# A change to a kernel

A Trainium2 kernel in Tile. Each change is traced through the code before it is run; then its result is given, and at the end why.

## The inputs

From the reference program:

~~~python
D_MODEL = 1024
BATCH = 1
SEQ = 256
DEPTH = 2
CHUNK = 64
N_MEM = 256
ROPE_THETA = 10000.0
LN_EPS = 1e-5
POOL_GROUPS = 4
POOL_GROUP_DIM = 128
POOL_WINDOWS = (2, 4, 8, 16)
POOL_WIDTH = POOL_GROUPS * POOL_GROUP_DIM
ATT_HEADS = 8
ATT_HEAD_DIM = 64
ATT_WIDTH = ATT_HEADS * ATT_HEAD_DIM
IDX_HEADS = 8
IDX_HEAD_DIM = 64
TOPK_MAX = 256
Q_BLOCK = 128
MEM_HEADS = 4
MEM_HEAD_DIM = 128
MEM_WIDTH = MEM_HEADS * MEM_HEAD_DIM
N_BRANCH = 3
BRANCH_WIDTH = 512
IN_WIDTHS = (POOL_WIDTH, ATT_WIDTH, ATT_WIDTH, ATT_WIDTH, IDX_HEADS * IDX_HEAD_DIM,
             IDX_HEAD_DIM, IDX_HEADS, MEM_WIDTH, N_BRANCH * D_MODEL)
D_IN = sum(IN_WIDTHS)
N_EXPERTS = 16
N_GROUPS = 4
EXPERTS_PER_GROUP = N_EXPERTS // N_GROUPS
TOP_K_EXPERTS = 2
GROUP_SCORE_TOPK = 2
D_EXPERT = 512
MOE_BLOCK = 128
DN_ALPHA = (2 * DEPTH) ** 0.25
DN_BETA = (8 * DEPTH) ** -0.25
kernel_name = 'hybrid_pool_dsa_mem_moe_deepnorm'
_drawn_inputs = setup_inputs
def setup_inputs(seed: int = 0) -> dict:
    key = jax.random.key(seed)
    ks = jax.random.split(key, 20)
    f32 = jnp.float32
    nrm = lambda k, shape, scale: jax.random.normal(k, shape, f32) * scale
    return {
        'x': nrm(ks[0], (BATCH, SEQ, D_MODEL), 1.0),
        'mem': nrm(ks[1], (BATCH, N_MEM, D_MODEL), 1.0),
        'positions': jnp.broadcast_to(jnp.arange(SEQ, dtype=jnp.int32)[None], (BATCH, SEQ)),
        'w_in': nrm(ks[2], (DEPTH, D_MODEL, D_IN), D_MODEL ** -0.5),
        'b_in': nrm(ks[3], (DEPTH, D_IN), 0.02),
        'pool_w': nrm(ks[4], (DEPTH, POOL_GROUPS, POOL_GROUP_DIM, POOL_GROUP_DIM), POOL_GROUP_DIM ** -0.5),
        'pool_scale': 1.0 + nrm(ks[5], (DEPTH, POOL_WIDTH), 0.02),
        'w_mem_kv': nrm(ks[6], (DEPTH, D_MODEL, 2 * MEM_WIDTH), D_MODEL ** -0.5),
        'w_br': nrm(ks[7], (DEPTH, N_BRANCH, BRANCH_WIDTH, D_MODEL), DN_BETA * BRANCH_WIDTH ** -0.5),
        'w_out': nrm(ks[8], (DEPTH, D_MODEL, D_MODEL), DN_BETA * D_MODEL ** -0.5),
        'ln1_g': 1.0 + nrm(ks[9], (DEPTH, D_MODEL), 0.02),
        'ln1_b': nrm(ks[10], (DEPTH, D_MODEL), 0.02),
        'w_router': nrm(ks[11], (D_MODEL, N_EXPERTS), D_MODEL ** -0.5),
        'router_bias': nrm(ks[12], (N_EXPERTS,), 0.01),
        'w1': nrm(ks[13], (DEPTH, N_EXPERTS, D_MODEL, D_EXPERT), D_MODEL ** -0.5),
        'w3': nrm(ks[14], (DEPTH, N_EXPERTS, D_MODEL, D_EXPERT), D_MODEL ** -0.5),
        'w2': nrm(ks[15], (DEPTH, N_EXPERTS, D_EXPERT, D_MODEL), DN_BETA * D_EXPERT ** -0.5),
        'ln2_g': 1.0 + nrm(ks[16], (DEPTH, D_MODEL), 0.02),
        'ln2_b': nrm(ks[17], (DEPTH, D_MODEL), 0.02),
    }
def setup_inputs(seed=0):
    import zlib
    import numpy as np
    out = dict(_drawn_inputs(seed))
    spreads = {}
    factors = {'b_in': 3.962, 'pool_scale': 6.046}
    for name, (base, spread) in spreads.items():
        noise = np.random.default_rng([zlib.crc32(name.encode()), seed]).standard_normal(out[name].shape)
        drawn = base * np.exp(spread * noise) if base else spread * noise
        out[name] = __import__('jax').numpy.asarray(drawn.astype(out[name].dtype))
    for name, factor in factors.items():
        out[name] = (out[name] * factor).astype(out[name].dtype)
    return out
~~~

## The kernel

This version passes the check below. Parts that the changes do not touch are left out, as marked.

~~~python
import math
from contextlib import ExitStack
import numpy as np
import concourse.bacc as _bacc
import concourse.bass as bass
import concourse.tile as tile
from concourse import mybir
from concourse.bass_utils import run_bass_kernel_spmd
F32 = mybir.dt.float32
F32R = mybir.dt.float32r
BF = mybir.dt.bfloat16
I32 = mybir.dt.int32
U32 = mybir.dt.uint32
AF = mybir.ActivationFunctionType
OP = mybir.AluOpType
AX = mybir.AxisListType
PSUM = bass.MemoryType.PSUM
D = 1024
T = 256
NL = 2
NE = 16
CAP = 64
ALPHA = float((2 * NL) ** 0.25)
EPS = 1e-5
WINDOWS = (2, 4, 8, 16)
LOOK = 2
BACK = 2.0
POLL = 2
GLIM = 2.6
VLIM = 1.0
TOL = 0.0
HOOK = None
C_ID, C_RK, C_I4, C_SGN, C_INVF, C_N = 0, 128, 192, 196, 197, 198
P_BC, P_PS, P_LN, P_RB, P_N = 0, 90, 98, 162, 178
L_WR, L_FIX, L_ONE, L_TRI, L_N = 0, 128, 192, 320, 448
B_IQ, B_Q, B_K, B_MQ, B_U, B_G, B_IKW, NB = 0, 4, 8, 12, 16, 20, 44, 45
class Clock:
    WAIT = 0.15
    SAME = {"P": 0.0, "V": 0.12, "A": 0.12, "G": 0.12}
    def __init__(self):
        self.c = {e: 0.0 for e in "PVAG"}
        self.w, self.r, self.banks, self.psum = {}, {}, {}, set()
    @staticmethod
    def _key(a):
        ap = a.ap
        lo = a.offset % ap[0][0]
        return a.tensor.name, lo, lo + sum((c - 1) * st for st, c in ap[1:]) + 1
    @staticmethod
    def _size(a):
        n = 1
        for _, c in a.ap[1:]:
            n *= c
        return n
    def when(self, a, e):
        n, lo, hi = self._key(a)
        return max([t + (self.WAIT if by != e else self.SAME[e]) for l, h, t, by in self.w.get(n, ()) if l < hi and lo < h], default=0.0)
    def now(self, e):
        return max(self.c[e], self.c["P"])
    def alloc(self, tag, bufs, t):
        b = self.banks.setdefault(tag, [None] * bufs)
        old = b[-bufs]
        n = t.tensor.name
        b.append(n)
        self.psum.add(n)
        self.w[n] = [(0, 1 << 20, self.r.get(old, 0.0), "")]
        return t
    def bank(self, tag, k):
        b = self.banks.get(tag)
        if b is None:
            return 0.0
        bufs = {"pj": 2, "at": 4, "tr": 2}[tag]
        return max(self.r.get(b[len(b) - bufs + i], 0.0) for i in range(k))
# ... lines 73 to 89 left out
    def add(self, e, outs, ins, kind):
        t = self.c[e]
        for a in ins + outs:
            t = max(t, self.when(a, e))
        t += self.cost(e, outs, ins, kind)
        self.c[e] = t
        for a in ins:
            n = a.tensor.name
            self.r[n] = max(self.r.get(n, 0.0), t)
        for a in outs:
            n, lo, hi = self._key(a)
            self.w[n] = [x for x in self.w.get(n, ()) if not (lo <= x[0] and x[1] <= hi)] + [(lo, hi, t, e)]
class Engine:
    def __init__(self, eng, key, clock):
        self.eng, self.key, self.clock = eng, key, clock
    def __getattr__(self, kind):
        f = getattr(self.eng, kind)
        def call(*args, **kw):
            aps = [a for a in args if hasattr(a, "tensor")]
            outs = [kw[k] for k in ("out", "accum_out") if k in kw]
            if "out" not in kw:
                outs.insert(0, aps.pop(0))
            ins = aps + [v for k, v in kw.items() if k not in ("out", "accum_out") and hasattr(v, "tensor")]
            self.clock.add(self.key, outs, ins, kind)
            r = f(*args, **kw)
            if HOOK is not None:
                HOOK(r, self.key, self.clock.c[self.key], outs[0].tensor.name)
            return r
        return call
def body(tc, out, xT, xtok, memT, pos, cst, par, lay, pw, vb, lnr, wi, wik, wm, wb, wo, w1, w3, w2):
# ... lines 120 to 122 left out
    V, S, G, PE = (Engine(e, k, clk) for e, k in ((nc.vector, "V"), (nc.scalar, "A"), (nc.gpsimd, "G"), (nc.tensor, "P")))
    ctx.enter_context(tc.manual_schedule())
    cp = ctx.enter_context(tc.tile_pool(name="cp", bufs=1))
    slots = ctx.enter_context(tc.tile_pool(name="slots", bufs=1))
    sm = ctx.enter_context(tc.tile_pool(name="sm", bufs=2))
    ps = ctx.enter_context(tc.tile_pool(name="ps", bufs=2, space=PSUM))
    def pj(name):
        return clk.alloc("pj", 2, ps.tile([128, 512], F32, name=name, tag="pj", bufs=2))
    def at(name):
        return clk.alloc("at", 4, ps.tile([128, 512], F32, name=name, tag="at", bufs=4))
    def tr(name):
        return clk.alloc("tr", 2, ps.tile([128, 512], F32, name=name, tag="tr", bufs=2))
    NH = 24
    fl_ = [f"H{i}" for i in range(NH)]
    held = {}
    stream = []
    live = {}
    nxt = [0]
    limit = [0]
    def take(name, shape, dt=F32):
        assert fl_, (name, sorted(held))
        h = fl_.pop(0)
        held[name] = h
        return slots.tile(shape, dt, name=name, tag=h)
    def again(slot, name, shape, dt=F32):
        return slots.tile(shape, dt, name=name, tag=held[slot])
    def pump():
        while nxt[0] < len(stream) and fl_ and len(live) < limit[0]:
            key, shape, src = stream[nxt[0]]
            t = take("ck_" + "_".join(map(str, key)), shape)
            if key == (NL - 1, "w2", NE // 2 - 1, 3):
                for n in range(2):
                    nc.sync.dma_start(t[:, 4 * n:4 * n + 4], src[:, 4 * n:4 * n + 4])
            else:
                nc.sync.dma_start(t, src)
            live[key] = t
            nxt[0] += 1
    def free(*names):
        for n in names:
            fl_.append(held.pop(n))
        pump()
    def ring(n):
        limit[0] = n
        pump()
    def get(*key):
        return live[key]
    def done(*key):
        live.pop(key)
        free("ck_" + "_".join(map(str, key)))
    def done_as(name, *key):
        live.pop(key)
        held[name] = held.pop("ck_" + "_".join(map(str, key)))
    def plan(l):
        def add(key, src, c):
            stream.append(((l,) + key, [128, src.shape[-1] // c, c], src.rearrange("p (k c) -> p k c", c=c)))
# ... lines 178 to 180 left out
        for nm in order:
# ... lines 182 to 204 left out
    C = cp.tile([128, C_N], F32, name="C")
    P = cp.tile([128, P_N], F32, name="P")
    xt = cp.tile([128, 2, D], F32, name="xt")
    ident = C[:, C_ID:C_ID + 128]
    tri = cp.tile([128, 128], BF, name="tri")
    ones = cp.tile([128, 128], BF, name="ones")
    half = cp.tile([128, 2], F32, name="half")
    gs8 = cp.tile([128, 2, 8], F32, name="gs8")
    Z = {}
    def bc1(a, n):
        return a.rearrange("p (o k) -> p o k", o=1).broadcast_to([128, n, a.shape[-1]])
    def bcl(a, n):
        return a.rearrange("p (k o) -> p k o", o=1).broadcast_to([128, a.shape[-1], n])
    def bias(l, b):
        return P[:, P_BC + l * NB + b:P_BC + l * NB + b + 1]
    def ln_col(l, w, k):
        o = P_LN + (l * 4 + w) * 8 + k
        return P[:, o:o + 1]
# ... lines 223 to 241 left out
    def chain(g):
        chains.append([g, None])
    def flag(*names):
        return False, lambda: all(n in flags for n in names)
    def rdy(*aps, bank=None, n=1, e="P"):
        return True, lambda: (all(clk.when(a, e) <= clk.now(e) + (e != "P") * TOL for a in aps)
                              and (bank is None or clk.bank(bank, n) + clk.WAIT <= clk.now(e)))
    deferred = []
    def run_deferred():
        while deferred:
            deferred.pop(0)()
    def unit(view, a, b, fn):
        queue.append((first.pop() if first else split(view, a, b), fn))
        run_deferred()
        if len(queue) > LOOK:
            step()
    def step():
        (h, lo), fn = queue.pop(0)
        fn(h, lo)
        run_chains()
    def flush():
        while queue:
            run_deferred()
            step()
        run_deferred()
    def settle(upto=None):
        while chains and upto not in flags:
            n = len(chains), clk.c["P"]
            run_chains()
            if (len(chains), clk.c["P"]) == n:
                k = [c[1] for c in chains]
                run_chains(True)
                if k == [c[1] for c in chains]:
                    assert queue
                    flush()
    def split_x(raw, nm):
        hi = take(nm + "_h", [128, 8, 256], F32R)
        lo = take(nm + "_l", [128, 8, 256], F32R)
        for q in range(4):
            qs = slice(2 * q, 2 * q + 2)
            S.copy(hi[:, qs], raw[:, qs])
            V.tensor_tensor(lo[:, qs], raw[:, qs], hi[:, qs].bitcast(F32), op=OP.subtract)
        return hi, lo
    nsplit = [0]
    nmm = [0]
    def split(view, a, b):
        t = again(f"sp{nsplit[0] % 3}", "wsp", [128, 2, 1024], F32R)
        hi = t[:, 0, 0:a * b].rearrange("p (a b) -> p a b", b=b)
        lo = t[:, 1, 0:a * b].rearrange("p (a b) -> p a b", b=b)
        S.copy(hi, view)
        nsplit[0] += 1
        fast = clk.c["G"] + 2.3 < clk.c["P"] + GLIM and clk.c["V"] > clk.c["P"] + VLIM
        (G if fast else V).tensor_tensor(lo, view, hi.bitcast(F32), op=OP.subtract)
        return hi, lo
    def mm3(p, ah, al, bh, bl, first, last):
        PE.matmul(p, ah, bh, start=first, stop=False)
        PE.matmul(p, ah, bl, start=False, stop=False)
        PE.matmul(p, al, bh, start=False, stop=last)
        nmm[0] += 1
        if not last and nmm[0] % POLL == 0:
            run_chains()
    def unit_cm(l, nm, i, c, x, evac, m=128, last=False):
        ck = get(l, nm, i)
        def fn(h, lo):
            p = pj(nm)[0:m, 0:256]
            for k in range(8):
                mm3(p, h[:, k], lo[:, k], x[0][:, k], x[1][:, k], k == 0, k == 7)
            evac(p)
        unit(ck[:, :, c * m:(c + 1) * m], 8, m, fn)
        if last:
            done(l, nm, i)
    def units_cm4(l, nm, x, evac, which=(0, 1)):
        for i in which:
            for c in range(2):
                def ev(p, b=2 * i + c):
                    evac(b, p)
                    if b == 3:
                        flags[nm] = 1
                unit_cm(l, nm, i, c, x, ev, last=c == 1)
    def units_tm(l, nm, x, evac):
        for hf in range(2):
# ... lines 323 to 340 left out
    def swaps(s, t):
        for a, b in ((0, 32), (32, 0), (64, 96), (96, 64)):
            if a < 64:
                S.copy(s[a:a + 32], t[b:b + 32])
            else:
                V.tensor_copy(s[a:a + 32], t[b:b + 32])
                yield
    def rotate(t, s, nb):
        G.tensor_tensor(s, s, bc1(Z["sin"], nb), op=OP.mult)
        V.tensor_tensor(t, t, bc1(Z["cos"], nb), op=OP.mult)
        yield rdy(s, e="V")
        V.tensor_tensor(t, t, s, op=OP.add)
    def rstd_of(mv, meanwhile=None):
        ve = sm.tile([128, 2], F32, name="ve", tag="ve")
        y = sm.tile([128, 2], F32, name="yn", tag="yn")
        z = sm.tile([128, 2], F32, name="zn", tag="zn")
# ... lines 357 to 361 left out
        V.tensor_tensor(z, y, y, op=OP.mult)
        V.tensor_tensor(z, z, ve, op=OP.mult)
        V.scalar_tensor_tensor(y, z, 1.5, y, op0=OP.add, op1=OP.mult)
        return y
    def load_gb(l, w):
        gb = take("gb", [128, 2, D])
        o = (l * 4 + w) * D
        nc.gpsimd.dma_start(gb, bass.AP(tensor=lnr.tensor, offset=lnr.offset + o, ap=[[0, 128], [D, 2], [1, D]]))
        return gb
    def row_pairs(nm, lhs, rhs, i):
        K = 128 * (i + 1)
        done_ = {}
        def box(h):
            if h % 4 == 0:
                for d in range(2):
                    done_[h + d] = at(nm).rearrange("p (a k) -> p a k", k=256)
                for hh in range(h, h + 4):
                    r = slice((hh % 2) * 64, (hh % 2) * 64 + 64)
                    PE.matmul(done_[h + hh % 2][:, (hh - h) // 2, 0:K], lhs[r, hh // 2, i * 128:(i + 1) * 128], rhs(r, hh),
                              start=True, stop=True)
            return done_[h]
        return box
    def spread(l, w, hf):
        p = tr("ln")
        for kk in range(4):
            PE.transpose(p[:, kk * 128:(kk + 1) * 128], ln_col(l, w, 4 * hf + kk).broadcast_to([128, 128]), ident)
        return p
    def warm(n):
        p = at("warm")
        for i in range(n):
            PE.matmul(p.rearrange("p (a b) -> p a b", b=128)[:, 0:2], ones, bc1(ones, 2), start=True, stop=True)
# ... lines 393 to 432 left out
    def begin_layer(l):
        if l:
            for i in range(3):
                held[f"sp{i}"] = fl_.pop(0)
        return {"mkv": take("mkv", [128, 2, 4, 256])}
    def begin_aux():
        for a in ("aux", "aux2", "aux3"):
            Z[a] = take(a, [128, 2048])
# ... lines 441 to 444 left out
    for hf in range(2):
# ... lines 446 to 448 left out
    live[key] = ck
# ... lines 450 to 459 left out
    rc = cp.tile([128, 2], F32, name="rc")
# ... lines 461 to 472 left out
    for hf in range(2):
# ... lines 474 to 480 left out
    X = {"x": x0}
# ... lines 482 to 497 left out
    def mk_units(l, mem, mkv, which=(0, 1)):
        units_cm4(l, "mk", mem, lambda c, p: S.copy(mkv[:, 0, c], p), which)
    for l in range(NL):
        E = ahead
        def mem_units():
            mem = E["mem"]
            mkv = E["mkv"]
            if l == 0:
                mk_units(l, mem, mkv)
            mvv = mkv[:, 1].rearrange("p (i a) t -> p i (a t)", i=2)
            units_tm(l, "mv", mem, lambda i, hf, p: S.copy(mvv[:, i, hf * 256:(hf + 1) * 256], p))
# ... lines 509 to 525 left out
        iw = sm.tile([128, 2, 8], F32, name="iw", tag="iw", bufs=1)
        bmask = [aux[:, 512 + 256 * i:768 + 256 * i] for i in range(2)]
        def c_index():
# ... lines 529 to 547 left out
            for i in range(2):
                K = 128 * (i + 1)
# ... lines 550 to 569 left out
                for r in range(8):
                    m8 = sm.tile([128, 8], F32, name="m8", tag="m8")
# ... lines 572 to 590 left out
        def c_att():
# ... lines 592 to 594 left out
            for i in range(2):
                K = 128 * (i + 1)
                nk = i + 1
                mx = sm.tile([128, 8], F32, name="mx", tag="mx")
                nm = sm.tile([128, 8], F32, name="nm", tag="nm")
                su = sm.tile([128, 8], F32, name="su", tag="su")
# ... lines 601 to 650 left out
        def c_mem():
# ... lines 652 to 660 left out
            for i in range(2):
                ts_ = slice(i * 128, (i + 1) * 128)
                mx = sm.tile([128, 4], F32, name="mmx", tag="mmx")
                nm = sm.tile([128, 4], F32, name="mnm", tag="mnm")
                su = sm.tile([128, 4], F32, name="msu", tag="msu")
# ... lines 666 to 739 left out
        wc = sm.tile([128, 32], F32, name="wc", tag="wc", bufs=1)
# ... lines 741 to 757 left out
        def ev_bias(t, b0):
            return lambda c, p: S.activation(t[:, c], p, AF.Identity, bias=bias(l, b0 + c))
        units_cm4(l, "iq", x, ev_bias(iq, B_IQ))
        def ev(p):
            S.activation(ikw, p, AF.Identity, bias=bias(l, B_IKW)[0:72])
            flags["ikw"] = 1
# ... lines 764 to 784 left out
        def gate(n, c):
            b = 3 * c + n
            return gt[b // 8][:, b % 8]
# ... lines 788 to 808 left out
                    def ev(p, n=n, c=2 * cp_ + c):
                        raw = "att" not in flags or "memo" not in flags
                        S.activation(gate(n, c), p, AF.Identity if raw else AF.Sigmoid, bias=bias(l, B_G + 8 * n + c))
                        if raw:
                            raws.append(3 * c + n)
# ... lines 814 to 816 left out
        def begin_wb():
            free("x_h", "x_l", "aux", "aux3")
            mg.append(take("mg_0", [128, 2, 4, 256], F32R))
            ring(13)
# ... lines 821 to 824 left out
            def wb_mm(h, lo, n, k0):
                p = (pj("wb") if n < 2 else tr("wb"))[:, 0:256]
                for k in range(4):
                    mm3(p, h[:, k0 + k], lo[:, k0 + k], brs[n][:, 0, k], brs[n][:, 1, k], k == 0, k == 3)
                return p
# ... lines 830 to 853 left out
                def fin():
                    h, lo = mg[c // 4][:, 0, c % 4], mg[c // 4][:, 1, c % 4]
                    S.copy(h, m)
                    V.tensor_tensor(lo, m, h.bitcast(F32), op=OP.subtract)
# ... lines 858 to 861 left out
        st = sm.tile([128, 2, 4, 6], F32, name="st", tag="st")
# ... lines 863 to 915 left out
        mv = sm.tile([128, 2, 2], F32, name="mvar", tag="mvar")
        for i in range(2):
            V.bn_aggr(mv[:, i], st[:, i])
        nm = sm.tile([128, 2], F32, name="nmean", tag="mnm")
        nb = sm.tile([128, 2], F32, name="nb", tag="msu")
        lt = sm.tile([128, 2, 16], F32, name="lt", tag="r_lt", bufs=1)
        def centred():
            V.tensor_scalar(nm, mv[:, :, 0], -1.0, None, op0=OP.mult)
            for i in range(2):
                V.scalar_tensor_tensor(lt[:, i], wc[:, 0:16], nm[:, i:i + 1], lg[i], op0=OP.mult, op1=OP.add)
# ... lines 926 to 928 left out
        def rt(shape, name, dt=F32):
            return sm.tile(shape, dt, name=name, tag="r_" + name, bufs=1)
# ... lines 931 to 933 left out
        V.tensor_tensor(nb, nm, y, op=OP.mult)
# ... lines 935 to 973 left out
        V.tensor_scalar(mb, val, float(np.float32(2.0e38)), None, op0=OP.is_equal)
# ... lines 975 to 977 left out
        PE.matmul(rk[:, 16:32], tri, mb[:, 1], start=False, stop=True)
        PE.matmul(rk[:, 32:48], ones, mb[:, 0], start=True, stop=False)
        PE.matmul(rk[:, 32:48], ones, mb[:, 1], start=False, stop=True)
        rkv = rk[:, 0:48].rearrange("p (i e) -> p i e", e=16)
        rkm = rt([128, 2, 16], "rkm")
        V.scalar_tensor_tensor(rkm, mb, -1024.0, rkv[:, 0:2], op0=OP.mult, op1=OP.add)
        XG = [take("xg", [128, 8, 256])]
        gsl = rt([128, 8], "gsl")
        Gt = rt([128, 2, 16], "Gt")
        Go = rt([128, 2, 16], "Go")
        fl = rt([1, 1], "fl", I32)
        PT, PQ = {}, {}
        ppt = []
        def slot():
            if not ppt:
                t = again("ppt", "ppt", [128, 4, 2, 256], F32R)
                ppt.extend(t[:, i] for i in range(4))
            ppt.append(ppt.pop(0))
            return ppt[-1]
        def onehot(qd):
            if qd == 0:
                Pq = sm.tile([128, 2, 256], F32R, name="Pq", tag="pq", bufs=1)
            else:
                Pq = slot()
            PQ[qd] = Pq
            for i in range(2):
                V.tensor_tensor(Pq[:, i].rearrange("p (e r) -> p e r", r=64), bc1(C[:, C_RK:C_RK + 64], 4),
                                bcl(rkm[:, i, 4 * qd:4 * qd + 4], 64), op=OP.is_equal)
        def gather(qd, c0=0, c1=8):
            Pq = PQ[qd]
            if qd == 1:
                XG[0] = again("xg", "xg", [128, 8, 256])
            xg = XG[0]
            for c in range(c0, c1):
                o = (tr("gx") if c % 2 == 0 else pj("gx"))[:, 0:256]
                for i in range(2):
                    for hl in range(2):
                        PE.matmul(o, nh[hl][:, i, c * 128:(c + 1) * 128], Pq[:, i],
                                  start=i == 0 and hl == 0, stop=i == 1 and hl == 1)
                if (c < 4 if qd == 0 else c % 2 == 0):
                    S.activation(xg[:, c], o, AF.Identity, bias=ln_col(l, 1, c), scale=ln_col(l, 0, c))
                else:
                    V.tensor_scalar(xg[:, c], o, ln_col(l, 0, c), ln_col(l, 1, c), op0=OP.mult, op1=OP.add)
        def gates_moe():
            tmp = rt([128, 2, 16], "tmp")
            V.tensor_tensor(tmp, mb, sco, op=OP.mult)
            ws = rt([128, 2], "ws")
            V.tensor_reduce(ws, tmp, axis=AX.X, op=OP.add)
            V.reciprocal(ws, ws)
            V.tensor_tensor(Gt, tmp, bcl(ws, 16), op=OP.mult)
            V.scalar_tensor_tensor(Go, rkv[:, 0:2], float(CAP), Gt, op0=OP.is_ge, op1=OP.mult)
            cm = rt([128, 1], "cm")
            V.tensor_reduce(cm, rkv[:, 2], axis=AX.X, op=OP.max)
            V.tensor_scalar(fl, cm[0:1], float(CAP), None, op0=OP.is_gt)
        def placement(qd):
            Pq = PQ.pop(qd)
            p = tr("gs")
            for jj in range(2):
                for i in range(2):
                    PE.matmul(p[:, jj * 16:(jj + 1) * 16], Pq[:, i, jj * 128:(jj + 1) * 128].bitcast(F32), Gt[:, i],
                              start=i == 0, stop=i == 1)
            for jj in range(2):
                j = 2 * qd + jj
                V.tensor_copy(gsl[0:64, j:j + 1], p[0:64, jj * 16 + 2 * j:jj * 16 + 2 * j + 1])
                V.tensor_copy(gsl[64:128, j:j + 1], p[64:128, jj * 16 + 2 * j + 1:jj * 16 + 2 * j + 2])
            p = tr("pt")
            for jj in range(2):
                for i in range(2):
                    PE.transpose(p[:, jj * 256 + i * 128:jj * 256 + (i + 1) * 128],
                                 Pq[:, i, jj * 128:(jj + 1) * 128].bitcast(F32), ident)
            t = slot()
            V.tensor_copy(t, p.rearrange("p (j t) -> p j t", t=256))
            PT[qd] = t
        def overflow():
            v_ = nc.values_load(fl[0:1, 0:1], min_val=0, max_val=1)
            with tc.If(v_ > 0):
                xo = again("xg", "xo", [128, 8, 256])
                for k in range(8):
                    p = tr("oxt")
                    for i in range(2):
                        PE.matmul(p[:, i * 128:(i + 1) * 128], nh[0][:, i, k * 128:(k + 1) * 128].bitcast(F32),
                                  ident, start=True, stop=False)
                        PE.matmul(p[:, i * 128:(i + 1) * 128], nh[1][:, i, k * 128:(k + 1) * 128].bitcast(F32),
                                  ident, start=False, stop=True)
                    V.tensor_scalar(xo[:, k], p[:, 0:256], ln_col(l, 0, k), ln_col(l, 1, k), op0=OP.mult, op1=OP.add)
                for e in range(NE):
                    yo = [at("yo") for _ in range(4)]
                    for f in range(4):
                        wt = again("yt", "wt", [128, 2, 8, 128])
                        fs = slice(f * 128, (f + 1) * 128)
                        j, a = e // 2, e % 2
                        for i, w in enumerate((w1, w3)):
                            nc.sync.dma_start(wt[:, i].rearrange("p (q k) c -> p q k c", k=2),
                                              w[l, j].rearrange("p (q e k c) -> p q e k c", q=4, e=2, k=2)[:, :, a, :, fs])
                        ph = [pj("oh1"), pj("oh3")]
                        for w in range(2):
                            for k in range(8):
                                PE.matmul(ph[w][:, 0:256], wt[:, w, k], xo[:, k], start=k == 0, stop=k == 7)
                        w2t = again("yt", "w2t", [128, 1280])
                        ht = w2t[:, 1024:1280]
                        S.activation(ht, ph[0][:, 0:256], AF.Silu)
                        V.tensor_tensor(ht, ht, ph[1][:, 0:256], op=OP.mult)
                        o = 2048 * f + 1024 * a
                        parts = [(0, o, 1024)]
                        if j == NE // 2 - 1:
                            parts = [(0, 2048 * (f // 2) + 1024 * a + 512 * (f % 2), 512)]
                            if l + 1 < NL:
                                parts += [(256 * q, 2048 * q + 1024 * a + 256 * f, 256) for q in (2, 3)]
                            else:
                                parts += [(512, 4096 + 1024 * a + 256 * f, 256)]
                                parts += [(768 + 128 * n, 6144 + 1024 * n + 512 * a + 128 * f, 128) for n in range(2)]
                        for d, o, n in parts:
                            nc.sync.dma_start(w2t[:, d:d + n], w2[l, j, :, o:o + n])
                        for i in range(2):
                            for hf in range(2):
                                PE.matmul(yo[2 * i + hf], ht[:, i * 128:(i + 1) * 128], w2t[:, hf * 512:(hf + 1) * 512],
                                          start=f == 0, stop=f == 3)
                    for i in range(2):
                        for hf in range(2):
                            xs = xt[:, i, hf * 512:(hf + 1) * 512]
                            V.scalar_tensor_tensor(xs, yo[2 * i + hf], Go[:, i, e:e + 1], xs, op0=OP.mult, op1=OP.add)
        st2 = sm.tile([128, 2, 4, 6], F32, name="st2", tag="st")
        def combine_part(j, yt, a, b, bank=tr):
            for i in range(2):
                p = bank("cb")[:, 0:b - a]
                sel = PT[j // 2][:, j % 2, i * 128:(i + 1) * 128]
                if l + 1 == NL and j == NE // 2 - 1:
                    PE.matmul(p, sel.bitcast(F32), yt[:, 0, a:b].bitcast(F32), start=True, stop=True)
                else:
                    for hl in range(2):
                        PE.matmul(p, sel, yt[:, hl, a:b], start=hl == 0, stop=hl == 1)
                xs = xt[:, i, a:b]
                if j == 0:
                    V.scalar_tensor_tensor(xs, xs, ALPHA, p, op0=OP.mult, op1=OP.add)
                else:
                    V.tensor_tensor(xs, xs, p, op=OP.add)
        def combine(j, yt):
            for hf in range(2):
                combine_part(j, yt, hf * 512, hf * 512 + 512)
        def stats(a, b):
            for q in range(a // 256, b // 256):
                for i in range(2):
                    V.bn_stats(st2[:, i, q], xt[:, i, q * 256:q * 256 + 256])
        def early_mem(j):
            return j == NE // 2 - 1 and l + 1 < NL
        onehot(0)
        for i in range(2):
            V.tensor_scalar(xt[:, i, 512:], xt[:, i, 512:], mv[:, i, 0:1], y[:, i:i + 1], op0=OP.subtract, op1=OP.mult)
            V.tensor_tensor(nh[1][:, i, 512:], xt[:, i, 512:], nh[0][:, i, 512:].bitcast(F32), op=OP.subtract)
        gather(0, 0, 4)
        free("aux2")
        ring(NH if l + 1 == NL else NH - 3)
        prev = None
        for j in range(NE // 2):
# ... lines 1132 to 1145 left out
            for nm in ("w1", "w3"):
# ... lines 1147 to 1151 left out
                for q in range(4):
                    for kk in range(2):
                        k = 2 * q + kk
                        for a in range(2):
                            o = jj * 128 + a * 64
                            PE.matmul(p[a * 64:(a + 1) * 64], XG[0][:, k, o:o + 64], get(l, nm, j, q)[:, 2 * a + kk],
                                      start=k == 0, stop=k == 7)
                    if j == 0 and q == 3:
                        done_as("hs" if nm == "w1" else "ppt", l, nm, j, q)
                    else:
                        done(l, nm, j, q)
                    if early and nm == "w3" and q % 2:
                        step()
                    if j == 0 and nm == "w1" and q == 1:
                        gather(0, 4, 8)
                        gates_moe()
                hp[nm] = p
                if nm == "w1":
                    hs = again("hs", "hs", [128, 4, 512])
                    S.activation(hs[:, 0], p, AF.Silu)
            V.tensor_tensor(hs[:, 1], hs[:, 0], hp["w3"], op=OP.mult)
            if prev is not None:
                combine_part(*prev, 0, 512)
            else:
                placement(0)
            def affine(hf):
                g_, b_ = spread(l, 0, hf), spread(l, 1, hf)
                for i in range(2):
                    xs = xt[:, i, hf * 512:hf * 512 + 512]
                    V.tensor_tensor(xs, xs, g_, op=OP.mult)
                    V.tensor_tensor(xs, xs, b_, op=OP.add)
            def rest():
                if jj == 0 and j:
                    placement(qd)
                if j == 0:
                    onehot(1)
                    affine(0)
                if prev is not None:
                    combine_part(*prev, 512, 1024, at)
                if j == 1:
                    overflow()
                if jj == 1 and qd < 3:
                    gather(qd + 1)
                    if qd < 2:
                        onehot(qd + 2)
            if early:
                rest()
            if j == NE // 2 - 1:
                free("xg")
                if early:
                    begin_aux()
# ... lines 1203 to 1205 left out
                    mk_units(l + 1, mem_hl, ahead["mkv"], (1,))
            p = at("ht")
            for f in range(4):
                PE.transpose(p[:, f * 128:(f + 1) * 128], hs[:, 1, f * 128:(f + 1) * 128], ident)
            S.copy(hs[:, 2], p)
            if not early:
                rest()
            hT = hs[:, 2].rearrange("p (f s) -> p f s", s=128)
            if j == NE // 2 - 1:
                yt = take("yt7", [128, 2, D], F32R)
            if j == 0:
                ring(NH if l + 1 == NL else NH - 6)
            def scaled(p, a, b):
                if tail:
                    S.activation(yt[:, 0, a:b].bitcast(F32), p, AF.Copy, scale=gsl[:, j:j + 1])
                    return
                S.activation(yt[:, 0, a:b], p, AF.Copy, scale=gsl[:, j:j + 1])
                V.scalar_tensor_tensor(yt[:, 1, a:b], p, gsl[:, j:j + 1], yt[:, 0, a:b].bitcast(F32),
                                       op0=OP.mult, op1=OP.subtract)
            if j < NE // 2 - 1:
                yp = [pj("y"), pj("y")]
                for f in range(4):
                    for hf in range(2):
                        for a in range(2):
                            PE.matmul(yp[hf][a * 64:(a + 1) * 64], hT[:, f, a * 64:(a + 1) * 64],
                                      get(l, "w2", j, f)[:, a, hf * 512:(hf + 1) * 512], start=f == 0, stop=f == 3)
                    if j == 0 and f == 3:
                        done_as("yt", l, "w2", j, f)
                    else:
                        done(l, "w2", j, f)
                yt = again("yt", "yt", [128, 2, D], F32R)
                for hf in range(2):
                    scaled(yp[hf], hf * 512, hf * 512 + 512)
                if j == 0:
                    affine(1)
                prev = (j, yt)
                if "gb" in held:
                    gb = again("gb", "gb", [128, 2, D])
                    for w in range(2):
                        for hf in range(2):
                            S.copy(gb[:, w, hf * 512:hf * 512 + 512], spread(l, 2 + w, hf))
                continue
            pieces = [(0, 512), (512, 768)] + ([(768, 896), (896, 1024)] if tail else [(768, 1024)])
            for n, (lo_, hi_) in enumerate(pieces):
                p = (at if n >= 2 else pj)("y")[:, 0:hi_ - lo_]
                for f in range(4):
                    q = f // 2 if n == 0 else min(n, 2) + 1
                    for a in range(2):
                        w = get(l, "w2", j, q)
                        if n == 0:
                            w = w[:, 4 * a + 2 * (f % 2):4 * a + 2 * (f % 2) + 2].rearrange("p k c -> p (k c)")
                        elif hi_ - lo_ == 128:
                            w = w[:, 4 * (n - 2) + 2 * a + f // 2, 128 * (f % 2):128 * (f % 2) + 128]
                        else:
                            w = w[:, 4 * a + f]
                        PE.matmul(p[a * 64:(a + 1) * 64], hT[:, f, a * 64:(a + 1) * 64], w, start=f == 0, stop=f == 3)
                    if f % 2 == 1 and n == 0 or f == 3 and n and hi_ % 256 == 0:
                        done(l, "w2", j, q)
                scaled(p, lo_, hi_)
                if n == 1:
                    combine_part(j, yt, 0, 512)
                    stats(0, 512)
                if n == 2 and tail:
                    combine_part(j, yt, 512, 768)
                    stats(512, 768)
            free("hs", "yt")
            if l + 1 == NL:
                free("ppt")
        mv2 = sm.tile([128, 2, 2], F32, name="mvar2", tag="mvar")
        nb2 = sm.tile([128, 2], F32, name="nb2", tag="msu")
        last = NE // 2 - 1
        def finish_stats():
            for i in range(2):
                V.bn_aggr(mv2[:, i], st2[:, i])
            y2 = rstd_of(mv2)
            V.scalar_tensor_tensor(nb2, mv2[:, :, 0], -1.0, y2, op0=OP.mult, op1=OP.mult)
            return y2
        if l + 1 < NL:
            def next_x(l=l, yt=yt):
                for q in (2, 3):
                    yield rdy(yt[:, 1, q * 256:q * 256 + 256], bank="tr", n=2)
                    combine_part(last, yt, q * 256, q * 256 + 256)
                    stats(q * 256, q * 256 + 256)
                free("yt7", "ppt")
                gb = load_gb(l, 2)
                y2 = finish_stats()
                yield rdy(y2)
                V.tensor_scalar(xt[:, 0], xt[:, 0], mv2[:, 0, 0:1], y2[:, 0:1], op0=OP.subtract, op1=OP.mult)
                S.activation(xt[:, 1], xt[:, 1], AF.Identity, bias=nb2[:, 1:2], scale=y2[:, 1:2])
                xr = take("xraw", [128, 8, 256])
                hi = take("x_h", [128, 8, 256], F32R)
                lo = take("x_l", [128, 8, 256], F32R)
                def parts(k):
                    qs = slice(k - 1, k + 1)
                    S.copy(hi[:, qs], xr[:, qs])
                    V.tensor_tensor(lo[:, qs], xr[:, qs], hi[:, qs].bitcast(F32), op=OP.subtract)
                for k2 in range(4):
                    yield rdy(xt, bank="at")
                    p = at("xtr").rearrange("p (k t) -> p k t", t=256)
                    for kk in range(2):
                        for i in range(2):
                            k = 2 * k2 + kk
                            PE.transpose(p[:, kk, i * 128:(i + 1) * 128], xt[:, i, k * 128:(k + 1) * 128], ident)
                    k = 2 * k2
                    S.activation(xr[:, k], p[:, 0], AF.Identity, bias=ln_col(l, 3, k), scale=ln_col(l, 2, k))
                    V.tensor_scalar(xr[:, k + 1], p[:, 1], ln_col(l, 2, k + 1), ln_col(l, 3, k + 1), op0=OP.mult, op1=OP.add)
                    if k2:
                        parts(2 * k2 - 1)
                parts(7)
                X["x"] = (hi, lo)
                free("xraw")
                flags["x"] = 1
                for i in range(2):
                    for o, op in ((0, OP.mult), (1, OP.add)):
                        yield True, lambda t=clk.c["P"] + 9.0: clk.c["P"] >= t
                        G.tensor_tensor(xt[:, i], xt[:, i], gb[:, o], op=op)
                free("gb")
            chain(next_x())
        else:
            combine_part(last, yt, 768, 896)
            combine_part(last, yt, 896, 1024, at)
            stats(768, 1024)
            y2 = finish_stats()
            def block(i, hf):
                return xt[:, i, hf * 512:hf * 512 + 512], gb[:, 0, hf * 512:hf * 512 + 512], gb[:, 1, hf * 512:hf * 512 + 512]
            def store(i, hf):
                nc.sync.dma_start(out[0, i * 128:(i + 1) * 128, hf * 512:(hf + 1) * 512], block(i, hf)[0])
            for i, hf in ((1, 0), (0, 1), (1, 1)):
                xs = block(i, hf)[0]
                S.activation(xs, xs, AF.Identity, bias=nb2[:, i:i + 1], scale=y2[:, i:i + 1])
            for i, hf, e in ((0, 0, None), (1, 0, G), (0, 1, V), (1, 1, V)):
                xs, g_, b_ = block(i, hf)
# ... lines 1338 to 1346 left out
def constants():
    c = np.zeros((128, C_N), np.float32)
    p = np.arange(128)
    c[:, C_ID:C_ID + 128] = np.eye(128)
    c[:, C_RK:C_RK + 64] = np.arange(64) - 1024
    c[:, C_I4:C_I4 + 4] = np.arange(4)
    c[:, C_SGN] = np.where(p % 64 < 32, -1.0, 1.0)
    inv = (10000.0 ** (-np.arange(32) / 32.0)).astype(np.float32)
    c[:, C_INVF] = inv[p % 32]
    return c
def layer_constants(w_router):
    c = np.zeros((128, L_N), np.float32)
    p = np.arange(128)
    c[:, L_WR:L_WR + 128] = kmajor(w_router)
    t = np.arange(16)
    for g, w in enumerate(WINDOWS):
        c[:, L_FIX + 16 * g:L_FIX + 16 * g + 16] = (np.float32(w) / np.minimum(t + 1, w).astype(np.float32))
    c[:, L_ONE:L_ONE + 128] = 1.0
    c[:, L_TRI:L_TRI + 128] = p[:, None] < p[None, :]
    return c
def kmajor(w):
    return np.ascontiguousarray(w.reshape(-1, 128, w.shape[-1]).transpose(1, 0, 2)).reshape(128, -1)
def kernel(x, mem, positions, w_in, b_in, pool_w, pool_scale, w_mem_kv, w_br, w_out, ln1_g, ln1_b,
           w_router, router_bias, w1, w3, w2, ln2_g, ln2_b):
    A = lambda a: np.asarray(a)
    x, mem, w_in, b_in = A(x), A(mem), A(w_in), A(b_in)
    w_mem_kv, w_br, w_out, w1, w3, w2 = A(w_mem_kv), A(w_br), A(w_out), A(w1), A(w3), A(w2)
# ... lines 1374 to 1410 left out
    last = arr["w2"][:, -1]
# ... lines 1412 to 1415 left out
    aps = {n: nc.dram_tensor(n, a.shape, mybir.dt.from_np(a.dtype), kind="ExternalInput").ap() for n, a in arr.items()}
    o = nc.dram_tensor("out_0_dram", (1, T, D), F32, kind="ExternalOutput").ap()
# ... lines 1418 to 1422 left out
~~~

## The check

Each version is built for the chip and then run in the instruction-level simulator with its race detector on. The run must end, and the outputs must be finite and agree with the reference within bounds. A version can fail by a data race, a semaphore race, a deadlock, NaN or inf, wrong values, a read of memory that it has not written, or a refusal by the build. The simulator fills memory that was never written with NaN and refuses most reads of bytes that still belong to an earlier tile. Tile gives a tile its slot at its first write; tiles of one tag take their slots in the order in which the code first writes them, while other ready work may be reordered; a deadlock over slots is found when the kernel is built.

## Change 1, to the kernel above

~~~diff
--- before.py
+++ after.py
@@ -987,19 +987,12 @@
         Go = rt([128, 2, 16], "Go")
         fl = rt([1, 1], "fl", I32)
         PT, PQ = {}, {}
-        ppt = []
+        ppt = [sm.tile([128, 2, 256], F32R, name="Pq", tag="pq", bufs=1)]
         def slot():
-            if not ppt:
-                t = again("ppt", "ppt", [128, 4, 2, 256], F32R)
-                ppt.extend(t[:, i] for i in range(4))
             ppt.append(ppt.pop(0))
             return ppt[-1]
         def onehot(qd):
-            if qd == 0:
-                Pq = sm.tile([128, 2, 256], F32R, name="Pq", tag="pq", bufs=1)
-            else:
-                Pq = slot()
-            PQ[qd] = Pq
+            Pq = PQ[qd] = slot()
             for i in range(2):
                 V.tensor_tensor(Pq[:, i].rearrange("p (e r) -> p e r", r=64), bc1(C[:, C_RK:C_RK + 64], 4),
                                 bcl(rkm[:, i, 4 * qd:4 * qd + 4], 64), op=OP.is_equal)
@@ -1009,7 +1002,7 @@
                 XG[0] = again("xg", "xg", [128, 8, 256])
             xg = XG[0]
             for c in range(c0, c1):
-                o = (tr("gx") if c % 2 == 0 else pj("gx"))[:, 0:256]
+                o = (tr if c % 2 == 0 else at)("gx")[:, 0:256]
                 for i in range(2):
                     for hl in range(2):
                         PE.matmul(o, nh[hl][:, i, c * 128:(c + 1) * 128], Pq[:, i],
@@ -1063,17 +1056,17 @@
                 for e in range(NE):
                     yo = [at("yo") for _ in range(4)]
                     for f in range(4):
-                        wt = again("yt", "wt", [128, 2, 8, 128])
+                        wt = again("hs", "wt", [128, 2, 8, 128])
                         fs = slice(f * 128, (f + 1) * 128)
                         j, a = e // 2, e % 2
                         for i, w in enumerate((w1, w3)):
-                            nc.sync.dma_start(wt[:, i].rearrange("p (q k) c -> p q k c", k=2),
+                            nc.gpsimd.dma_start(wt[:, i].rearrange("p (q k) c -> p q k c", k=2),
                                               w[l, j].rearrange("p (q e k c) -> p q e k c", q=4, e=2, k=2)[:, :, a, :, fs])
-                        ph = [pj("oh1"), pj("oh3")]
+                        ph = [tr("oh1"), tr("oh3")]
                         for w in range(2):
                             for k in range(8):
                                 PE.matmul(ph[w][:, 0:256], wt[:, w, k], xo[:, k], start=k == 0, stop=k == 7)
-                        w2t = again("yt", "w2t", [128, 1280])
+                        w2t = again("hs", "w2t", [128, 1280])
                         ht = w2t[:, 1024:1280]
                         S.activation(ht, ph[0][:, 0:256], AF.Silu)
                         V.tensor_tensor(ht, ht, ph[1][:, 0:256], op=OP.mult)
@@ -1087,7 +1080,7 @@
                                 parts += [(512, 4096 + 1024 * a + 256 * f, 256)]
                                 parts += [(768 + 128 * n, 6144 + 1024 * n + 512 * a + 128 * f, 128) for n in range(2)]
                         for d, o, n in parts:
-                            nc.sync.dma_start(w2t[:, d:d + n], w2[l, j, :, o:o + n])
+                            nc.gpsimd.dma_start(w2t[:, d:d + n], w2[l, j, :, o:o + n])
                         for i in range(2):
                             for hf in range(2):
                                 PE.matmul(yo[2 * i + hf], ht[:, i * 128:(i + 1) * 128], w2t[:, hf * 512:(hf + 1) * 512],
@@ -1098,22 +1091,25 @@
                             V.scalar_tensor_tensor(xs, yo[2 * i + hf], Go[:, i, e:e + 1], xs, op0=OP.mult, op1=OP.add)
         st2 = sm.tile([128, 2, 4, 6], F32, name="st2", tag="st")
         def combine_part(j, yt, a, b, bank=tr):
+            o = a if j == NE // 2 - 1 else 0
             for i in range(2):
                 p = bank("cb")[:, 0:b - a]
                 sel = PT[j // 2][:, j % 2, i * 128:(i + 1) * 128]
-                if l + 1 == NL and j == NE // 2 - 1:
-                    PE.matmul(p, sel.bitcast(F32), yt[:, 0, a:b].bitcast(F32), start=True, stop=True)
+                if yt.dtype == F32:
+                    PE.matmul(p, sel.bitcast(F32), yt[:, 0, a:b], start=True, stop=True)
                 else:
                     for hl in range(2):
-                        PE.matmul(p, sel, yt[:, hl, a:b], start=hl == 0, stop=hl == 1)
+                        PE.matmul(p, sel, yt[:, hl, o:o + b - a], start=hl == 0, stop=hl == 1)
                 xs = xt[:, i, a:b]
                 if j == 0:
                     V.scalar_tensor_tensor(xs, xs, ALPHA, p, op0=OP.mult, op1=OP.add)
                 else:
                     V.tensor_tensor(xs, xs, p, op=OP.add)
-        def combine(j, yt):
-            for hf in range(2):
-                combine_part(j, yt, hf * 512, hf * 512 + 512)
+        def scaled(j, yt, p, a, b):
+            S.activation(yt[:, 0, a:b], p, AF.Copy, scale=gsl[:, j:j + 1])
+            if yt.dtype == F32R:
+                V.scalar_tensor_tensor(yt[:, 1, a:b], p, gsl[:, j:j + 1], yt[:, 0, a:b].bitcast(F32),
+                                       op0=OP.mult, op1=OP.subtract)
         def stats(a, b):
             for q in range(a // 256, b // 256):
                 for i in range(2):
@@ -1157,7 +1153,11 @@
                             PE.matmul(p[a * 64:(a + 1) * 64], XG[0][:, k, o:o + 64], get(l, nm, j, q)[:, 2 * a + kk],
                                       start=k == 0, stop=k == 7)
                     if j == 0 and q == 3:
-                        done_as("hs" if nm == "w1" else "ppt", l, nm, j, q)
+                        done_as("hs" if nm == "w1" else "yt", l, nm, j, q)
+                        if nm == "w3":
+                            yt = again("yt", "yt", [128, 4, 512], F32R)
+                            ppt.extend(yt[:, i].rearrange("p (i t) -> p i t", t=256) for i in (2, 3))
+                            ppt.append(ppt.pop(0))
                     else:
                         done(l, nm, j, q)
                     if early and nm == "w3" and q % 2:
@@ -1167,12 +1167,14 @@
                         gates_moe()
                 hp[nm] = p
                 if nm == "w1":
-                    hs = again("hs", "hs", [128, 4, 512])
-                    S.activation(hs[:, 0], p, AF.Silu)
-            V.tensor_tensor(hs[:, 1], hs[:, 0], hp["w3"], op=OP.mult)
-            if prev is not None:
-                combine_part(*prev, 0, 512)
-            else:
+                    hs = again("hs", "hs", [128, 2, 512])
+                    sil, hid = hs[:, 0], hs[:, 1]
+                    S.activation(sil, p, AF.Silu)
+                    if prev is not None:
+                        combine_part(prev[0], yt, 0, 512)
+                        scaled(prev[0], yt, prev[1], 0, 512)
+            V.tensor_tensor(sil, sil, hp["w3"], op=OP.mult)
+            if prev is None:
                 placement(0)
             def affine(hf):
                 g_, b_ = spread(l, 0, hf), spread(l, 1, hf)
@@ -1184,16 +1186,13 @@
                 if jj == 0 and j:
                     placement(qd)
                 if j == 0:
-                    onehot(1)
                     affine(0)
                 if prev is not None:
-                    combine_part(*prev, 512, 1024, at)
-                if j == 1:
-                    overflow()
-                if jj == 1 and qd < 3:
+                    combine_part(prev[0], yt, 512, 1024, at)
+                if jj == 0 and qd < 3:
+                    onehot(qd + 1)
+                if jj == 1 and 0 < qd < 3:
                     gather(qd + 1)
-                    if qd < 2:
-                        onehot(qd + 2)
             if early:
                 rest()
             if j == NE // 2 - 1:
@@ -1206,22 +1205,15 @@
                     mk_units(l + 1, mem_hl, ahead["mkv"], (1,))
             p = at("ht")
             for f in range(4):
-                PE.transpose(p[:, f * 128:(f + 1) * 128], hs[:, 1, f * 128:(f + 1) * 128], ident)
-            S.copy(hs[:, 2], p)
+                PE.transpose(p[:, f * 128:(f + 1) * 128], sil[:, f * 128:(f + 1) * 128], ident)
+            S.copy(hid, p)
             if not early:
                 rest()
-            hT = hs[:, 2].rearrange("p (f s) -> p f s", s=128)
+            hT = hid.rearrange("p (f s) -> p f s", s=128)
             if j == NE // 2 - 1:
-                yt = take("yt7", [128, 2, D], F32R)
+                y7 = take("yt7", [128, 2, D], F32 if tail else F32R)
             if j == 0:
-                ring(NH if l + 1 == NL else NH - 6)
-            def scaled(p, a, b):
-                if tail:
-                    S.activation(yt[:, 0, a:b].bitcast(F32), p, AF.Copy, scale=gsl[:, j:j + 1])
-                    return
-                S.activation(yt[:, 0, a:b], p, AF.Copy, scale=gsl[:, j:j + 1])
-                V.scalar_tensor_tensor(yt[:, 1, a:b], p, gsl[:, j:j + 1], yt[:, 0, a:b].bitcast(F32),
-                                       op0=OP.mult, op1=OP.subtract)
+                ring(NH if l + 1 == NL else NH - 5)
             if j < NE // 2 - 1:
                 yp = [pj("y"), pj("y")]
                 for f in range(4):
@@ -1229,16 +1221,14 @@
                         for a in range(2):
                             PE.matmul(yp[hf][a * 64:(a + 1) * 64], hT[:, f, a * 64:(a + 1) * 64],
                                       get(l, "w2", j, f)[:, a, hf * 512:(hf + 1) * 512], start=f == 0, stop=f == 3)
-                    if j == 0 and f == 3:
-                        done_as("yt", l, "w2", j, f)
-                    else:
-                        done(l, "w2", j, f)
-                yt = again("yt", "yt", [128, 2, D], F32R)
-                for hf in range(2):
-                    scaled(yp[hf], hf * 512, hf * 512 + 512)
+                    done(l, "w2", j, f)
+                scaled(j, yt, yp[0], 0, 512)
                 if j == 0:
                     affine(1)
-                prev = (j, yt)
+                if j == 1:
+                    overflow()
+                    gather(1)
+                prev = (j, yp[1])
                 if "gb" in held:
                     gb = again("gb", "gb", [128, 2, D])
                     for w in range(2):
@@ -1261,16 +1251,16 @@
                         PE.matmul(p[a * 64:(a + 1) * 64], hT[:, f, a * 64:(a + 1) * 64], w, start=f == 0, stop=f == 3)
                     if f % 2 == 1 and n == 0 or f == 3 and n and hi_ % 256 == 0:
                         done(l, "w2", j, q)
-                scaled(p, lo_, hi_)
+                scaled(j, y7, p, lo_, hi_)
                 if n == 1:
-                    combine_part(j, yt, 0, 512)
+                    combine_part(j, y7, 0, 512)
                     stats(0, 512)
                 if n == 2 and tail:
-                    combine_part(j, yt, 512, 768)
+                    combine_part(j, y7, 512, 768)
                     stats(512, 768)
-            free("hs", "yt")
-            if l + 1 == NL:
-                free("ppt")
+        free("hs")
+        if l + 1 == NL:
+            free("yt")
         mv2 = sm.tile([128, 2, 2], F32, name="mvar2", tag="mvar")
         nb2 = sm.tile([128, 2], F32, name="nb2", tag="msu")
         last = NE // 2 - 1
@@ -1281,12 +1271,12 @@
             V.scalar_tensor_tensor(nb2, mv2[:, :, 0], -1.0, y2, op0=OP.mult, op1=OP.mult)
             return y2
         if l + 1 < NL:
-            def next_x(l=l, yt=yt):
+            def next_x(l=l, y7=y7):
                 for q in (2, 3):
-                    yield rdy(yt[:, 1, q * 256:q * 256 + 256], bank="tr", n=2)
-                    combine_part(last, yt, q * 256, q * 256 + 256)
+                    yield rdy(y7[:, 1, q * 256:q * 256 + 256], bank="tr", n=2)
+                    combine_part(last, y7, q * 256, q * 256 + 256)
                     stats(q * 256, q * 256 + 256)
-                free("yt7", "ppt")
+                free("yt7", "yt")
                 gb = load_gb(l, 2)
                 y2 = finish_stats()
                 yield rdy(y2)
@@ -1322,8 +1312,8 @@
                 free("gb")
             chain(next_x())
         else:
-            combine_part(last, yt, 768, 896)
-            combine_part(last, yt, 896, 1024, at)
+            combine_part(last, y7, 768, 896)
+            combine_part(last, y7, 896, 1024, at)
             stats(768, 1024)
             y2 = finish_stats()
             def block(i, hf):
~~~

### Trace

1. Hunks in order.
- `ppt`, `slot`, `onehot`: the ring starts with the `pq` tile; all one-hots come from `slot()`.
- `gather`: odd `c` moves from PSUM tag `pj` to `at`.
- `overflow`: `wt` and `w2t` move to slot "hs", their DMAs to gpsimd, `ph` to `tr`.
- `combine_part`: source offset `o`, branch on `yt.dtype`; `scaled` takes `j, yt`.
- The chunk (0, w3, 3) becomes "yt", one tile [128,4,512] F32R; rows 2, 3 join `ppt`.
- `hs` shrinks to [128,2,512]; the product is in place in `sil`; the previous pair's combine and second `scaled` follow Silu.
- `rest`: one-hot and gather are rescheduled.
- `y7` is F32 on the tail; `ring(NH - 5)`.
- `overflow()` and `gather(1)` go to the end of j=1; `prev = (j, yp[1])`.
- Frees and names `y7`, "yt".

2. Lines 1132–1151 (`qd`, `jj`, `early`, `tail`, the allocation of `p` for w1/w3) and `plan` are left out. The printed uses `PT[j // 2]` and `j = 2 * qd + jj` give qd = j//2, jj = j%2.

3. Does the three-entry ring overwrite a live entry? A is `pq`, B is `yt[:,2]`, C is `yt[:,3]`. `onehot(0)` takes A. The extend gives [A,B,C] and the rotation gives [B,C,A].
- j=0: `placement(0)` PT0=B; `onehot(1)` PQ1=C.
- End of j=1: `gather(1)` reads C.
- j=2: `placement(1)` reads C, PT1=A. PQ0 was last read in `placement(0)`, after `gather(0, 4, 8)`. Then `combine_part(1, yt, 512, 1024, at)` reads PT0=B, and only afterwards `onehot(2)` writes B.
- j=3: combines of pair 2 read A; `gather(2)` reads B.
- j=4: PT2=C; combine of pair 3 reads A; `onehot(3)` writes A.
- j=5: `gather(3)` reads A.
- j=6: PT3=B, read by pairs 6 and 7, and "yt" is freed only after the last combine in `next_x`.

Every overwrite follows the last read in program order, and each entry is 2×256 = 512 elements.

4. Are the `yt` halves used in the right order? End of j: `scaled(j, yt, yp[0], 0, 512)` writes rows 0, 1 with output columns 0:512. After Silu of j+1, `combine_part(prev[0], yt, 0, 512)` reads them with o=0. `scaled(prev[0], yt, prev[1], 0, 512)` then overwrites them with columns 512:1024, and `rest` reads `o:o + b - a` = 0:512 into `xt[:, i, 512:1024]`. For j=7, o=a on `y7`, [128,2,1024]. `gsl[:, j]` comes from `placement(j//2)`, issued before the first `scaled` of an even j. `affine(0)` in `rest` of j=0 and `affine(1)` at its end both precede the combines of pair 0 in j=1, so the ALPHA product sees the affine values.

5. Can the late read of `yp[1]` deadlock tag `pj`, 2 banks? `yp[1]` of j stays live until after Silu of j+1. The w1 accumulator of j+1 is allocated in unseen lines. If it is `pj`, it takes the bank of `yp[0]`, already read. The w3 accumulator then takes whichever bank is released first, that of the w1 accumulator or that of `yp[1]`, whose reads need only w1, Silu and the `tr` combine, none of which depend on w3. Between the end of j and that point, `gather`, `overflow` and `spread` now use only `tr` and `at`. At j=7 the printed `step()` runs under `nm == "w3"`, after the read. Any `pj` unit issued in lines 1132–1145 for the early pair cannot be checked.

6. Tag `at`, 4 banks. At j=0, `gather(0, 4, 8)` sits inside the w1 group and takes two `at` tiles (c=5, 7), each evacuated at once. If the w1 accumulator is `at`, that makes three live at most. In `rest` of a pair that is not early, `ht` is already copied by `S.copy(hid, p)`; two "cb" and four "gx" tiles rotate, each with a reader that depends only on its own matmuls and on work traced before them. No cycle forms.

7. The overflow block. `yo` holds four `at` banks; `oxt`, `oh1` and `oh3` rotate over two `tr` banks, with both `ph` read by Silu and the multiply before the next f. `yp[1]` stays in `pj` across the block, which no longer touches `pj`. Slot "hs": the last read of `hs` for j=1 is the w2 matmuls on `hT`, issued before `overflow()`. `wt` (8 KiB) is consumed by the `ph` matmuls before `w2t` (5 KiB) is first written. Slot "xg": `xo` follows the w3 matmuls of j=1, and `gather(1)` takes a fresh `again("xg", ...)` after the block. `gather(2)` and `gather(3)` overwrite that tile after the w3 matmuls of j=3 and j=5. The block adds into `xt` after both ALPHA combines of pair 0, so the added part is not scaled. The gpsimd DMAs move DRAM to SBUF fp32 without PSUM or transpose; the Trainium skill, "DMA: Bandwidth & Descriptors", reserves only the transpose for the hardware queues. `wt[:, i]` needs 128×8 runs of 512 bytes.

8. In-place `V.tensor_tensor(sil, sil, hp["w3"])`: output and first input coincide exactly, with one PSUM input, the most that the Trainium skill, "PSUM — Partial Sum Buffer", allows VectorE. `hid` is written by `S.copy` before `hT` is read.

9. Does the slot count hold? Before the change, "hs" and "ppt" were held after w3 of j=0, and "yt" joined later, three in all. Now two are held and the ring is NH−5 = 19 instead of 18: 19+2 = 18+3. `done(l, "w2", 0, 3)` now frees that slot and the pump refills up to 19 live chunks, the same total. After j=7 the old code left "ppt" and "yt7" held; the new one leaves "yt" and "yt7". On the last layer `NH` is unchanged and one more slot streams. `take("yt7")` finds the slot released by `free("xg")` or a finished stream. The moved `free("hs")` runs at the same point after the loop.

10. Dtypes. `yt` now mixes `scaled` rows, one-hots and placements, all written through F32R views by `S.activation`, `V.scalar_tensor_tensor`, `V.tensor_tensor` and `V.tensor_copy`. `PT1` in A is F32R with shape [128,2,256]. On the tail, `y7` is F32: only row 0 is written and only `yt[:, 0, a:b]` is read, paired with `sel.bitcast(F32)`. `next_x` reads row 1 only for l+1 < NL, where `y7` is F32R provided `tail` means the last layer, as `pieces` and the final combines indicate. Whether an `again()` tile handle answers `.dtype` is not shown. `yt` is created inside the q loop after `done_as`; its first write, `placement(0)`, waits for the w3 matmuls on that chunk, which precede it on TensorE.

11. Weighing. No fault follows from the printed lines. The riskiest new access is the delayed read of `yp[1]` across `overflow()` and the next w1 group; it is closed by `ph = [tr("oh1"), tr("oh3")]` and `(tr if c % 2 == 0 else at)("gx")`, which keep `pj` untouched until `scaled(prev[0], yt, prev[1], 0, 512)`. The residual risks are a `pj` slot deadlock from unseen early units at j=7, and a build refusal over the slot assertion or dtypes. The version is expected to pass.

Verdict before the run: it passes the check (chance of passing: 72 in 100).

### Result

The version passed the check.

## Why change 1 passed

A near version deadlocked:

~~~text
DeadlockException: Deadlock detected!
Tile oh1_3572 (needed by I-3515, BassTileConditionalBlock from kernel.py::1046) is waiting for a slot of tag 'pj' of pool 'ps' (bufs=2); only 1 of that tag's slots is held (by y_3474), but this control-flow block can't start until as many are free as its body uses.
If the tiles on a line above must be live at the same time, raise bufs= for their tag or give some of them another tag.
  line 1408, in kernel: with tile.TileContext(nc) as tc:
~~~

From that version to this one:

~~~diff
--- before.py
+++ after.py
@@ -1063,5 +1063,5 @@
                             nc.gpsimd.dma_start(wt[:, i].rearrange("p (q k) c -> p q k c", k=2),
                                               w[l, j].rearrange("p (q e k c) -> p q e k c", q=4, e=2, k=2)[:, :, a, :, fs])
-                        ph = [pj("oh1"), pj("oh3")]
+                        ph = [tr("oh1"), tr("oh3")]
                         for w in range(2):
                             for k in range(8):
~~~

The riskiest point is the life of `yp[1]`. With `prev = (j, yp[1])`, this PSUM tile of tag `pj` is now read only in the next trip, by `scaled(prev[0], yt, prev[1], 0, 512)` after Silu. For j=1, `overflow()` is traced between its write and that read, so one of the two `pj` banks is held across `tc.If`.

The deciding rule comes from the message: a control-flow block cannot start until as many slots of a tag are free as its body uses, those already held by tiles that its body uses aside. The near version kept `ph = [pj("oh1"), pj("oh3")]`, which uses 2 slots with 1 free. The held tile y_3474, likely `yp[1]` of j=1, is released only by a read that stands after the block, so `oh1_3572` waited for ever and the build found the cycle.

The line `ph = [tr("oh1"), tr("oh3")]` removes every `pj` tile from the block. Both `tr` banks and all four `at` banks for `yo` have their earlier reads before the block.

The original kernel also has `pj` in that line. There both halves of `yp` were read by `scaled` at the end of their own trip, so no `y` tile was live at `overflow()`. No chip run is shown (not run).

The trace in hindsight. The forecast was right. Step 7 decided it: "`yp[1]` stays in `pj` across the block, which no longer touches `pj`"; step 11 named the `ph` line as the guard. The trace did not state the message's rule for a block's entry. Step 3 is false for the last layer: there `free("yt")` stands before `combine_part(last, y7, 768, 896)`, which still reads PT3 in that slot; only on the earlier layer is "yt" freed after the last combine. The pass shows that this did no harm. Steps 2, 5, 6 and 10 rested on left-out lines for `qd`, `jj`, `tail`, `early` and the w1/w3 accumulator's tag; step 9's free slot for `take("yt7")` was a guess. The pass settles the early units at j=7, the slot assertion and `.dtype` on the tile handles. It does not show that the body of `overflow` ran.

To carry over. When a change delays the last read of a PSUM tile past a `tc.If` block, count for each tag the slots held at the block's entry by tiles that its body does not use, plus the slots its body uses, and compare with `bufs`.
